# A change to a kernel

A Trainium2 kernel in raw Bass. Each change is traced through the code before it is run; then its result is given, and at the end why.

## The inputs

From the reference program:

~~~python
D_MODEL = 1024
BATCH = 1
SEQ = 512
DEPTH = 1
NSA_HEADS = 8
NSA_GROUPS = 2
HEADS_PER_GROUP = NSA_HEADS // NSA_GROUPS
HEAD_DIM = 64
NSA_WIDTH = NSA_HEADS * HEAD_DIM
KV_WIDTH = NSA_GROUPS * HEAD_DIM
CMP_BLOCK = 32
CMP_STRIDE = 16
CMP_HIDDEN = 256
SEL_BLOCK = 64
SEL_TOPK = 16
WINDOW = 512
Q_BLOCK = 64
ROPE_THETA = 10000.0
FORCED_SCORE = 1.0e4
NEG = -1.0e30
S5_WIDTH = D_MODEL // 2
S5_GROUP = 16
S5_GROUPS = S5_WIDTH // S5_GROUP
S5_STATE = 64
DT_MIN = 1.0e-3
DT_MAX = 1.0e-1
N_BRANCHES = 2
RMS_EPS = 1.0e-6
D_IN = NSA_WIDTH + 6 * KV_WIDTH + 3 * NSA_HEADS + NSA_WIDTH + 2 * S5_WIDTH + N_BRANCHES * D_MODEL
kernel_name = "hybrid_nsa_s5_gated_block"
~~~

The reference program's inputs, by name, type and shape:

~~~text
x: float32 [1, 512, 1024]
norm_g: float32 [1, 1024]
w_in: float32 [1, 1024, 4888]
cmp_pos_k: float32 [1, 32, 64]
cmp_pos_v: float32 [1, 32, 64]
cmp_w1_k: float32 [1, 2048, 256]
cmp_w2_k: float32 [1, 256, 64]
cmp_w1_v: float32 [1, 2048, 256]
cmp_w2_v: float32 [1, 256, 64]
s5_lam_re: float32 [1, 32, 64]
s5_lam_im: float32 [1, 32, 64]
s5_log_dt: float32 [1, 32]
s5_b_re: float32 [1, 32, 64, 16]
s5_b_im: float32 [1, 32, 64, 16]
s5_c_re: float32 [1, 32, 16, 64]
s5_c_im: float32 [1, 32, 16, 64]
s5_d: float32 [1, 512]
w_glu: float32 [1, 512, 512]
b_glu: float32 [1, 512]
w_proj_nsa: float32 [1, 512, 1024]
w_proj_s5: float32 [1, 512, 1024]
w_out: float32 [1, 1024, 1024]
final_g: float32 [1024]
~~~

## The kernel

This version passes the check below. Parts that the changes do not touch are left out, as marked.

~~~python
from contextlib import ExitStack
import concourse.bass as bass
from concourse import mybir
F32 = mybir.dt.float32
F32R = mybir.dt.float32r
ALU = mybir.AluOpType
ACT = mybir.ActivationFunctionType
AX_X = mybir.AxisListType.X
P = 128
T, D = 512, 1024
NT = T // P
KT = D // P
HEADS, GROUPS, DH = 8, 2, 64
HPG = HEADS // GROUPS
NC = 32
S5W = 512
SG, SC, SN = 32, 16, 64
CH = 4
NCH = T // CH
RUN, NRUN = 8, NCH // 8
RUN2 = 4
GP = SG // 2
EPS = 1.0e-6
BIG = 1.0e30
TWO_PI = 6.283185307179586
MAGIC = 12582912.0
PI_A, PI_B = 6.28125, 0.0019340515136718750
PI_C = TWO_PI - PI_A - PI_B
COL = dict(q=0, kc=512, vc=640, ksl=768, vsl=896, kwi=1024, vwi=1152, gl=1280, gn=1304, u=1816, gs=2328,
           mga=2840, mgb=3864)
VAL_N = 2 * P + 3 * HEADS
NRAW, NSPLIT = 3, 2
BLK = 1024
def weight_blocks():
    b = [(f"u{t}", 1) for t in range(4)] + [(f"q{t}", 1) for t in range(4)]
    b += [(n, 1) for n in ("ksl", "kwi", "kc", "vc", "val0", "val1", "val2")]
    b += [(f"w1k{i}", 0) for i in range(4)] + [(f"w1v{i}", 0) for i in range(4)]
    b += [(n, 1) for n in ("gs0", "gs1", "gs2", "gs3", "gn0", "gn1", "glu0", "gn2", "glu1", "gn3")]
    for dp in range(4):
        b += [(f"pb{dp}", 1), (f"mgb{2 * dp}", 1), (f"mgb{2 * dp + 1}", 1)]
        b += [(f"pa{dp}", 1), (f"mga{2 * dp}", 1), (f"mga{2 * dp + 1}", 1)]
    b += [(f"wo{q}_{h}", 1) for q in range(4) for h in range(2)]
    return b
F_LOW_AFTER = ["gn2", "glu1", "gn3", "pb0"]
O_LOW_AFTER = ["gn2", "gn3", "mgb0", "mgb1"]
def two_tiles(step, steps):
    k = steps.index(step)
    return 2 * k, 2 * k + 1
TILE_SETS = ((3,), (0, 1), (2,))
def attention_steps():
    return [(r, b, tiles) for r in range(HPG) for b in range(2) for tiles in TILE_SETS]
def width(tiles):
    return sum(P * (i + 1) for i in tiles)
def tile_offsets(tiles):
    return [(i, width(tiles[:k])) for k, i in enumerate(tiles)]
VAL_KT = [(0, 3), (3, 6), (6, 8)]
FILL = dict(gn0=(0, 3), gn1=(5, 8), glu0=(10, 11), glu1=(12, 13), gn2=(15, 18), glu2=(19, 20), glu3=(21, 22), gn3=(24, 26))
def fill_pieces():
    at = {}
    for job, (s0, s1) in FILL.items():
        n = 4 if job[:3] == "glu" else KT
        cuts = [n * k // (s1 - s0 + 1) for k in range(s1 - s0 + 2)]
        for k in range(s1 - s0 + 1):
            at[s0 + k] = (job, cuts[k], cuts[k + 1])
    return at
D_TERM_AT, GELU_AT, Z_SPLIT_AT = (4, 5), (5, 6), (6, 7)
LAG = 3
def bank_plan():
    uses, reads, jobs = [0] * 8, [0] * 8, {}
    def use(job, bank, nreads=1, nfills=1):
        before = reads[bank]
        uses[bank] += nfills
        reads[bank] += nreads
        jobs[job] = (bank, before, uses[bank], reads[bank])
    ring = [0]
    def pj(job, nreads=1, banks=tuple(range(8))):
        use(job, banks[ring[0] % len(banks)], nreads)
        ring[0] += 1
# ... lines 79 to 84 left out
        pj(f"CT{r}", 3)
    for t in range(1, 4):
        pj(f"u{t}")
    for t in range(4):
        pj(f"q{t}", 8)
    for n in ("ksl", "kwi"):
        pj(n, 5)
    for m in range(4):
        pj(f"WT{m}")
    pj("KR")
    pj("kc", 8)
    pj("TT0")
    pj("TT1")
    pj("vc", 8)
    for m in range(8):
        pj(f"S{m}")
    for i in range(NT):
        pj(f"V{i}", 2)
    for n in ("HK", "HV", "HT"):
        pj(n)
    pj("KCMP", GROUPS)
    pj("VCMP", 4)
    for t in range(4):
        pj(f"gs{t}")
    for m in range(2):
        pj(f"SCC{m}", 2)
    for m in range(8):
        pj(f"Y{m}")
    for g in range(GROUPS):
        pj(f"PET{g}")
    steps = attention_steps()
    NS = len(steps)
    for s in range(NS + LAG + 1):
        w = s - LAG
        if s < NS:
            for g in range(GROUPS):
                use(f"S{g}_{s}", 2 * (s % 2) + g, len(steps[s][2]))
        if 0 <= w < NS:
            for g in range(GROUPS):
                use(f"PT{g}_{w}", 4 + g)
        if w >= 1 and (w - 1) % 6 == 0:
            use(f"O{(w - 1) // 6}", 6, nfills=0)
        for job in FILL:
# ... lines 128 to 138 left out
def build_program(nc, a, out):
# ... lines 140 to 148 left out
    NS = len(steps)
    pieces = fill_pieces()
    rows_before = [2 * sum(len(t) for _, _, t in steps[:s]) for s in range(NS + 1)]
    J = bank_plan()
    ctx = ExitStack()
    with ctx:
        def sb(name, shape, dt=F32):
            return ctx.enter_context(nc.sbuf_tensor(name, shape, dt))
        def shared(name, size, *sets):
            made = {}
            for tensors in sets:
                with ExitStack() as once:
                    for n, shape, dt in tensors:
                        made[n] = once.enter_context(nc.sbuf_tensor(n, shape, dt))
            sb(name, [P, size])
            return made
        hT_hi = sb("hT_hi", [P, KT, T], F32R)
        hT_lo = sb("hT_lo", [P, KT, T], F32R)
        raw = sb("raw", [P, NRAW, BLK])
# ... lines 168 to 186 left out
        flat_k, flat_v, peT, e_cmp = (m[n] for n in ("flat_k", "flat_v", "peT", "e_cmp"))
# ... lines 188 to 198 left out
        b_rows, E, WT, prob, m_hi = m["b_rows"], (m["E_re"], m["E_nim"]), m["WT"], m["prob"], m["m_hi"]
        m = shared("room_3", 2 * GP * (RUN + 1) * NRUN,
                   [("X", [P, 2, GP, RUN + 1, NRUN], F32)],
                   [("z_hi", [P, 4, T], F32R), ("z_lo", [P, 4, T], F32R)],
                   [("m_lo", [P, KT, T], F32R)])
        X, z_hi, z_lo, m_lo = m["X"], m["z_hi"], m["z_lo"], m["m_lo"]
        m = shared("room_4", 4096,
                   [("rows", [P, 7, P], F32), ("dt_in", [P, 2], F32)],
                   [("TT", [P, GP, CH, SC], F32), ("sx_a", [P, 1024], F32), ("sx_b", [P, 1024], F32)],
                   [("yT", [P, 4, T], F32)],
                   [("f_hi", [P, 4, T], F32R), ("f_lo", [P, 4, T], F32R)])
        par_rows, dt_in = m["rows"], m["dt_in"]
        TT, sx_a, sx_b, yT, f_hi, f_lo = (m[n] for n in ("TT", "sx_a", "sx_b", "yT", "f_hi", "f_lo"))
        m = shared("room_t", 2048, [("rope", [P, 4, T], F32)], [("z", [P, 4, T], F32)])
        rope, z = m["rope"], m["z"]
        m = shared("room_m", 2048, [("swapped", [P, 4, T], F32)], [("sg_s5", [P, 4, T], F32)])
        swapped, sg_s5 = m["swapped"], m["sg_s5"]
        m = shared("room_5", 640, [("KR", [P, GP, SC], F32), ("shift", [P, CH - 1, P], F32)],
                   [("hidn", [GROUPS * NC, 2, 256], F32)])
        KR, shift, hidn = m["KR"], m["shift"], m["hidn"]
        m = shared("room_6", 512, [("CS", [P, SG, SC], F32)], [("v_blk", [P, GROUPS, HPG * DH], F32)])
        CS, v_blk = m["CS"], m["v_blk"]
        causal = sb("causal", [P, T])
        ident = sb("ident", [P, P])
        CT = sb("CT", [P, 2, GP, SC])
        s5p = sb("s5p", [P, 15, GP])
        pcol = sb("pcol", [P, 88])
        pos = pcol[:, 48:80].rearrange("p (r k) -> p r k", r=2)
        d_col, bias_glu = pcol[:, 80:84], pcol[:, 84:88]
        pw = sb("pw", [P, 2, CH, GP])
        pq = sb("pq", [P, 2, RUN, GP])
        ps = sb("ps", [P, 2, RUN2, GP])
        pwt = sb("pwt", [P, 2, CH, GP])
        hid = sb("hid", [P, 2, 2, GROUPS * NC])
        w2 = sb("w2", [P, 2, 2, DH])
        kcT = sb("kcT", [P, GROUPS, NC])
        cmask = sb("cmask", [P, 2, NT, NC])
        gate = sb("gate", [P, NT, HEADS, 3])
        nmax_c = sb("nmax_c", [P, NT, HEADS])
# ... lines 238 to 246 left out
        bank = [ctx.enter_context(nc.psum_tensor(f"bank{i}", [P, 512], F32)) for i in range(8)]
        def sem(name):
            return ctx.enter_context(nc.semaphore(name))
# ... lines 250 to 255 left out
        hi_done, lo_done, part_used = (sem(n) for n in ("w_hi_done", "w_lo_done", "w_part_used"))
# ... lines 257 to 264 left out
        qr_done, kr_done, gate_done, flat_zero, vz_done = (sem(n) for n in (
            "q_roped", "k_roped", "gates_done", "flat_zeroed", "v_blk_zeroed"))
# ... lines 267 to 276 left out
        u_scr = nc.dram_tensor("u_scratch", (S5W, CH, NCH), F32, kind="Internal").ap()
        y_scr = nc.dram_tensor("y_scratch", (S5W, CH, NCH), F32, kind="Internal").ap()
        def bk(job):
            return bank[J[job][0]]
        def open_bank(eng, job):
            b, before, _, _ = J[job]
            if before:
                eng.wait_ge(drained[b], before)
        def fill(ins, job):
            ins.then_inc(filled[J[job][0]], 1)
        def wait_fill(eng, job):
            b, _, fills, _ = J[job]
            eng.wait_ge(filled[b], fills)
        def drain(ins, job):
            ins.then_inc(drained[J[job][0]], 1)
        def wait_drained(eng, job):
            b, _, _, reads = J[job]
            eng.wait_ge(drained[b], reads)
# ... lines 295 to 311 left out
        def wait_used(eng, name):
            if last_job(name) is None:
                eng.wait_ge(part_used, part_at[name])
            else:
                wait_fill(eng, last_job(name))
        raw_count, count = {}, [0] * NRAW
        for k, (n, _) in enumerate(blocks):
            count[k % NRAW] += 32 if n[:3] == "val" or n[:2] in ("gn", "pa") else 16
            raw_count[n] = count[k % NRAW]
        def slot(name):
            return split_at[name] % NSPLIT
        def block_source(name):
# ... lines 324 to 343 left out
            return w[:, :, COL[base] + P * n:COL[base] + P * n + P], (KT, P)
        def view(buf, s, dims):
            return buf[:, s, 0:dims[0] * dims[1]].rearrange("p (k n) -> p k n", n=dims[1])
        def wdims(name):
            return block_source(name)[1]
# ... lines 349 to 351 left out
        def _(sp):
            for i in range(NT):
                sp.dma_start(x_sb[:, i, :], a["x"][0, P * i:P * i + P, :]).then_inc(x_in[i], 16)
            def u_to_scratch():
                for t in range(4):
                    wait_drained(sp, f"u{t}")
                    sp.dma_start(u_scr[P * t:P * t + P], u_perm[:, t]).then_inc(u_out, 16)
            def u_from_scratch():
                sp.wait_ge(u_out, 64)
                for m in range(4):
                    wait_drained(sp, f"WT{m}")
                wait_drained(sp, "KR")
                by_pos = u_scr.rearrange("(q r c) s k -> r s c q k", r=2, c=SC)
                for par in range(2):
                    for e in range(CH):
                        row = SN * par + SC * e
                        sp.dma_start(U_sh[row:row + SC], by_pos[par, CH - 1 - e]).then_inc(u_in, 16)
            def y_through_scratch():
                for m in range(8):
                    wait_drained(sp, f"Y{m}")
                by_pos = y_scr.rearrange("(q r c) s k -> r s c q k", r=2, c=SC)
                for par in range(2):
                    for j in range(CH):
                        row = SN * par + SC * j
                        sp.dma_start(by_pos[par, j], Y_sb[row:row + SC]).then_inc(y_out, 16)
                sp.wait_ge(y_out, 16 * 2 * CH)
                sp.dma_start(yT[:, :, :], y_scr.rearrange("(t p) s k -> p t (s k)", p=P)).then_inc(y_in, 16)
            def load(dst, src, s):
                sp.dma_start(dst, src).then_inc(s, 16)
            def small_loads():
                for r, n in enumerate(("s5_c_re", "s5_c_im")):
                    load(c_nat[:, r], a[n][0].rearrange("g c p -> (g c) p").rearrange("(t q) p -> q t p", q=P), c_in)
                load(shift[:, :, :], a["shift"], consts_in)
                load(rope[:, :, :], a["rope"], consts_in)
                load(causal[:, :], a["causal"], consts_in)
                load(cmask[:, :, :, :], a["cmask"], consts_in)
                for r, n in enumerate("kv"):
                    load(w2[:, r], a["cmp_w2_" + n][0].rearrange("(h p) d -> p h d", p=P), cmp_in)
            for k, (name, split) in enumerate(blocks):
# ... lines 391 to 403 left out
                elif name[:2] == "gn":
                    c = COL["gn"] + DH * int(name[2])
                    w = a["w_in"][0].rearrange("(kt p) n -> p kt n", p=P)
                    for g in range(GROUPS):
                        sp.dma_start(dst[:, :, DH * g:DH * g + DH],
                                     w[:, :, c + HPG * DH * g:c + HPG * DH * g + DH]).then_inc(full, 16)
                elif name[:2] == "pa":
                    c = 256 * int(name[2])
# ... lines 412 to 431 left out
        def _(pl):
            pl.wait_ge(dt_row_in, 16)
            nc.gpsimd.tensor_copy(par_rows[0:GP, 2, :].rearrange("p (r n) -> p r n", r=2),
                                  dt_in[0:GP, :].unsqueeze(2).broadcast_to((GP, 2, SN))).then_inc(dt_spread, 1)
            nc.gpsimd.memset(flat_k[:, :, :, NC - 1:NC], 0.0).then_inc(flat_zero, 1)
            nc.gpsimd.memset(kcT[:, :, :], 0.0).then_inc(kc_zero, 1)
            nc.gpsimd.memset(flat_v[:, :, :, NC - 1:NC], 0.0).then_inc(flat_zero, 1)
            def low_part(lo, whole, hi, tiles, ready, signal):
                for t in tiles:
                    pl.wait_ge(ready, t + 1)
                    nc.gpsimd.tensor_tensor(lo[:, t, :], whole[:, t, :], hi[:, t, :].bitcast(F32),
                                            ALU.subtract).then_inc(signal, 1)
# ... lines 444 to 462 left out
        def _(ac):
            ac.dma_start(ident[:, :], a["ident"]).then_inc(ident_in, 16)
            ac.dma_start(dt_in[0:GP, :], a["s5_log_dt"][0].rearrange("(q r) -> q r", r=2)).then_inc(dt_row_in, 16)
            for r, n in enumerate(("s5_lam_re", "s5_lam_im")):
# ... lines 467 to 474 left out
            def split_hi(j):
                name = split_names[j]
                dims, k = wdims(name), block_at[name]
                ac.wait_ge(raw_full[k % NRAW], raw_count[name])
                if j >= NSPLIT:
                    wait_used(ac, split_names[j - NSPLIT])
                nc.scalar.activation(view(w_hi, j % NSPLIT, dims), view(raw, k % NRAW, dims), ACT.Copy)\
                    .then_inc(hi_done, 1)
            def after(name):
                if split_at[name] + NSPLIT < len(split_names):
                    split_hi(split_at[name] + NSPLIT)
            def evacuate(job, dst, src, func=ACT.Copy, **kw):
                wait_fill(ac, job)
                drain(nc.scalar.activation(dst, src, func, **kw), job)
# ... lines 489 to 511 left out
            for t in range(4):
                evacuate(f"u{t}", u_perm[:, t].rearrange("p s (j m) -> p s j m", m=NRUN),
                         bk(f"u{t}")[:, :].rearrange("p (m j s) -> p s j m", s=CH, j=RUN))
                after(f"u{t}")
            for t in range(4):
                g = t // 2
                for half in range(2):
                    evacuate(f"q{t}", qn[DH * g:DH * g + DH, 2 * (t % 2) + half, :],
                             bk(f"q{t}")[DH * half:DH * half + DH, :], scale=-0.125)
                after(f"q{t}")
            after("ksl")
            after("kwi")
            for m in range(4):
                evacuate(f"WT{m}", WT[:, 4 * m:4 * m + 4, :].rearrange("p a b -> p (a b)"), bk(f"WT{m}")[:, :])
            evacuate("KR", KR[:, :, :].rearrange("p a b -> p (a b)"), bk("KR")[:, 0:GP * SC])
            after("kc")
            for k in range(2):
                evacuate(f"TT{k}", TT[:, :, 2 * k:2 * k + 2, :].rearrange("p g j c -> p j g c"),
                         bk(f"TT{k}")[:, :].rearrange("p (j g c) -> p j g c", j=2, c=SC))
            after("vc")
            for m in range(8):
                ri, quarter = m % 2, m // 2
                evacuate(f"S{m}", X[:, ri, 4 * quarter:4 * quarter + 4, 1:RUN + 1, :].rearrange("p q j m -> p q (j m)"),
                         bk(f"S{m}")[:, :].rearrange("p (q k) -> p q k", k=NCH))
            after("val0")
            for i in range(NT):
                evacuate(f"V{i}", v_tok[:, i].rearrange("p b c -> p (b c)"), bk(f"V{i}")[:, 0:2 * P])
                evacuate(f"V{i}", gate[:, i].rearrange("p h b -> p (h b)"), bk(f"V{i}")[:, 2 * P:VAL_N], ACT.Tanh, scale=0.5)
            for r, n in enumerate(("HK", "HV")):
                evacuate(n, hidn[:, r, :], bk(n)[0:GROUPS * NC, 0:256], ACT.Gelu_apprx_tanh)
            after("val1")
            after("val2")
            evacuate("HT", hid[:, :, :, :].rearrange("p r h n -> p (r h n)"), bk("HT")[:, 0:256])
            ac.wait_ge(kc_zero, 1)
            for g in range(GROUPS):
                rows = slice(DH * g, DH * g + DH)
                evacuate("KCMP", kcT[rows, g, :], bk("KCMP")[rows, 0:NC])
            ac.wait_ge(kr_done, 2)
            for t in range(4):
                evacuate(f"gs{t}", sg_s5[:, t, :], bk(f"gs{t}")[:, :], ACT.Silu)
                after(f"gs{t}")
            for m in range(2):
                ac.wait_ge(cs_done, m + 1)
                e = e_cmp[:, 2 * m:2 * m + 2]
                nc.scalar.activation(e, e, ACT.Exp, scale=-1.0).then_inc(ce_done, 1)
            for m in range(8):
                evacuate(f"Y{m}", Y_sb[:, 2 * m:2 * m + 2, :].rearrange("p a b -> p (a b)"), bk(f"Y{m}")[:, 0:2 * NCH])
            for g in range(GROUPS):
                evacuate(f"PET{g}", peT[:, g].rearrange("p i q -> p (i q)"), bk(f"PET{g}")[:, :])
            tanh_user = [None]
            def tanh_free(user):
                if tanh_user[0]:
                    wait_drained(ac, tanh_user[0])
                tanh_user[0] = user
            def fill_part(job):
                kind, t = job[:-1], int(job[-1])
                wait_fill(ac, job)
                tanh_free(job)
                bias = half_bias[:, t:t + 1] if kind == "glu" else 0.0
                nc.scalar.activation(tmp[:, 0, :], bk(job)[:, :], ACT.Tanh, scale=0.5, bias=bias).then_inc(th_done, 1)
                if kind != "glu":
                    after(job)
                elif t % 2:
                    after(f"glu{t // 2}")
            def copy_probs(w):
                n = width(steps[w][2])
                if w >= 2:
                    ac.wait_ge(pv_done, 2 * (w - 1))
                evacuate(f"PT1_{w}", probT[:, 2 * (w % 2) + 1, 0:n], bk(f"PT1_{w}")[:, 0:n])
            ac.wait_ge(bias_done, 1)
            for s in range(NS + LAG + 1):
# ... lines 583 to 592 left out
                if s in GELU_AT:
                    for t in two_tiles(s, GELU_AT):
                        ac.wait_ge(yd_done, t + 1)
                        nc.scalar.activation(z[:, t, :].rearrange("p (m j s) -> p s j m", s=CH, j=RUN),
                                             yT[:, t, :].rearrange("p (s j m) -> p s j m", j=RUN, m=NRUN),
                                             ACT.Gelu_apprx_tanh).then_inc(z_done, 1)
                if s in pieces and s == FILL[pieces[s][0]][1]:
                    fill_part(pieces[s][0])
# ... lines 601 to 629 left out
        def _(pe):
            def mm3(dst, w, x, first, last):
                nc.tensor.matmul(dst, w[0], x[1], start=first, stop=False, skip_group_check=True)
                nc.tensor.matmul(dst, w[1], x[0], start=False, stop=False, skip_group_check=True)
                return nc.tensor.matmul(dst, w[0], x[0], start=False, stop=last, skip_group_check=True)
            def weights(name):
                pe.wait_ge(lo_done, split_at[name] + 1)
                dims = wdims(name)
                return [view(w, slot(name), dims) for w in (w_hi, w_lo)]
            def hT(kt, cols=slice(0, T)):
                return hT_hi[:, kt, cols], hT_lo[:, kt, cols]
            def channel_major(job, name, wait_hT=False, kts=(0, KT)):
                w = weights(name)
                if kts[0] == 0:
                    open_bank(pe, job)
                for kt in range(*kts):
                    if wait_hT:
                        wait_drained(pe, f"xT{kt}")
                    ins = mm3(bk(job)[:, :], [v[:, kt, :] for v in w], hT(kt), kt == 0, kt == KT - 1)
                if kts[1] == KT:
                    fill(ins, job)
            def half_block(job, name, x, cols, kts=(0, 4)):
                w = weights(name)
                if kts[0] == 0:
                    open_bank(pe, job)
                for kt in range(*kts):
                    ins = mm3(bk(job)[:, :], [v[:, kt, cols:cols + P] for v in w], [v[:, kt, :] for v in x], kt == 0, kt == 3)
                if kts[1] == 4:
                    fill(ins, job)
            def four_transposes(job, sources):
                open_bank(pe, job)
                for n, src in enumerate(sources):
                    ins = nc.tensor.transpose(bk(job)[:, P * n:P * n + P], src, ident[:, :])
                fill(ins, job)
# ... lines 664 to 676 left out
            fill(ins, "PAR")
            channel_major("u0", "u0", wait_hT=True)
            pe.wait_ge(b_in, 16 * 2)
            open_bank(pe, "B")
# ... lines 681 to 703 left out
            fill(ins, "KR")
            channel_major("kc", "kc")
            pe.wait_ge(consts_in, 16 * 4)
            wait_drained(pe, "KR")
            for k in range(2):
                open_bank(pe, f"TT{k}")
                for jj in range(2):
                    j = 2 * k + jj
                    down = shift[:, j, :] if j < CH - 1 else ident[:, :]
                    ins = nc.tensor.matmul(bk(f"TT{k}")[:, 256 * jj:256 * jj + 256], down,
                                           KR[:, :, :].rearrange("p g c -> p (g c)"), start=True, stop=True,
                                           skip_group_check=True)
                fill(ins, f"TT{k}")
            channel_major("vc", "vc")
            pe.wait_ge(u_in, 16 * 2 * CH)
            for m in range(4):
                wait_drained(pe, f"WT{m}")
            for m in range(8):
                ri, quarter = m % 2, m // 2
                open_bank(pe, f"S{m}")
                for k in range(4):
                    gp = 4 * quarter + k
                    for par in range(2):
                        rows = slice(SN * par, SN * par + SN)
                        ins = nc.tensor.matmul(bk(f"S{m}")[rows, NCH * k:NCH * k + NCH],
                                               WT[rows, gp, SN * ri:SN * ri + SN], U_sh[rows, gp, :],
                                               start=True, stop=True, skip_group_check=True)
                fill(ins, f"S{m}")
            for n in range(3):
                w = weights(f"val{n}")
                k0, k1 = VAL_KT[n]
                for i in range(NT):
                    if n == 0:
                        open_bank(pe, f"V{i}")
                    for kt in range(k0, k1):
                        ins = mm3(bk(f"V{i}")[:, 0:VAL_N], hT(kt, slice(P * i, P * i + P)), [v[:, kt - k0, :] for v in w],
                                  kt == 0, kt == KT - 1)
                    if n == 2:
                        fill(ins, f"V{i}")
                if n < 2:
                    ins.then_inc(part_used, 1)
            pe.wait_ge(flat_zero, 2)
            for r, (n, flat) in enumerate((("k", flat_k), ("v", flat_v))):
                job = "H" + n.upper()
                wait_drained(pe, {"k": "kc", "v": "vc"}[n])
                open_bank(pe, job)
                for i in range(4):
                    k = block_at[f"w1{n}{i}"]
                    pe.wait_ge(raw_full[k % NRAW], raw_count[f"w1{n}{i}"])
                    w1 = view(raw, k % NRAW, (4, 256))
                    for kk in range(4):
                        ins = nc.tensor.matmul(bk(job)[0:GROUPS * NC, 0:256], flat[:, 4 * i + kk].rearrange("p g n -> p (g n)"),
                                               w1[:, kk, :], start=(i == 0 and kk == 0), stop=(i == 3 and kk == 3))
                    if i < 3:
                        ins.then_inc(part_used, 1)
                fill(ins, job)
            wait_drained(pe, "HK")
            wait_drained(pe, "HV")
            open_bank(pe, "HT")
            for r in range(2):
                for half in range(2):
                    c = 64 * (2 * r + half)
                    ins = nc.tensor.transpose(bk("HT")[:, c:c + 64], hidn[:, r, P * half:P * half + P], ident[0:64, 0:64])
            fill(ins, "HT")
            pe.wait_ge(cmp_in, 16 * 2)
            wait_drained(pe, "HT")
            open_bank(pe, "KCMP")
            for g in range(GROUPS):
                for half in range(2):
                    ins = nc.tensor.matmul(bk("KCMP")[DH * g:DH * g + DH, 0:NC], w2[:, 0, half, :],
                                           hid[:, 0, half, NC * g:NC * g + NC], start=(half == 0), stop=(half == 1))
            fill(ins, "KCMP")
            open_bank(pe, "VCMP")
            for r in range(HPG):
                for g in range(GROUPS):
                    for half in range(2):
                        ins = nc.tensor.matmul(bk("VCMP")[NC * r:NC * r + NC, DH * g:DH * g + DH],
                                               hid[:, 1, half, NC * g:NC * g + NC], w2[:, 1, half, :],
                                               start=(half == 0), stop=(half == 1))
            fill(ins, "VCMP")
            for t in range(4):
                channel_major(f"gs{t}", f"gs{t}")
            wait_drained(pe, "KCMP")
            for t in range(4):
                wait_drained(pe, f"q{t}")
            for m in range(2):
                open_bank(pe, f"SCC{m}")
                for ii in range(2):
                    i = 2 * m + ii
                    for r in range(HPG):
                        c = (ii * HPG + r) * GROUPS * NC
                        ins = nc.tensor.matmul(bk(f"SCC{m}")[:, c:c + GROUPS * NC], qn[:, r, P * i:P * i + P],
                                               kcT[:, :, :].rearrange("p g c -> p (g c)"), start=True, stop=True,
                                               skip_group_check=True)
                fill(ins, f"SCC{m}")
            wait_drained(pe, "TT0")
            wait_drained(pe, "TT1")
            pe.wait_ge(scan_done, 1)
            pe.wait_ge(e_built, 1)
            for m in range(8):
                open_bank(pe, f"Y{m}")
                for k in range(2):
                    gp = 2 * m + k
                    halves = [(slice(SN * par, SN * par + SN), bk(f"Y{m}")[SN * par:SN * par + SN, NCH * k:NCH * k + NCH])
                              for par in range(2)]
                    for rows, dst in halves:
                        nc.tensor.matmul(dst, TT[rows, gp].rearrange("p j c -> p (j c)"), U_sh[rows, gp, :],
                                         start=True, stop=False, skip_group_check=True)
                    for ri in range(2):
                        for rows, dst in halves:
# ... lines 814 to 822 left out
            def scores(s):
                r, b, tiles = steps[s]
                for g in range(GROUPS):
                    open_bank(pe, f"S{g}_{s}")
                for i, c in tile_offsets(tiles):
                    n = P * (i + 1)
                    for g in range(GROUPS):
                        rows = slice(DH * g, DH * g + DH)
                        ins = nc.tensor.matmul(bk(f"S{g}_{s}")[:, c:c + n], qr[rows, r, P * i:P * i + P],
                                               kr[rows, b, 0:n], start=True, stop=True, skip_group_check=True)
                        if i == tiles[-1]:
                            fill(ins, f"S{g}_{s}")
            def blocks_of(tiles):
                return [(kt, [(i, c) for i, c in tile_offsets(tiles) if i >= kt]) for kt in range(tiles[-1] + 1)]
# ... lines 837 to 870 left out
            pe.wait_ge(qr_done, 8)
            pe.wait_ge(kr_done, 2)
            for i in range(NT):
                wait_drained(pe, f"V{i}")
# ... lines 875 to 901 left out
            for q in range(4):
                for h in range(2):
                    w = weights(f"wo{q}_{h}")
                    for m in range(2):
# ... lines 906 to 908 left out
                        for ii in range(2):
                            i = 2 * m + ii
                            for kk in range(4):
                                kt = 4 * h + kk
                                pe.wait_ge(m_split, kt + 1) if q == 0 and m == 0 and ii == 0 else None
                                x = [v[:, kt, P * i:P * i + P] for v in (m_hi, m_lo)]
                                ins = mm3(bk(job)[:, 256 * ii:256 * ii + 256], x, [v[:, kk, :] for v in w],
# ... lines 916 to 918 left out
                    if h == 0:
                        ins.then_inc(part_used, 1)
        @block.vector
        def _(ve):
            V = nc.vector
            chain = [0]
            def link(ins):
                chain[0] += 1
                ins.then_inc(dve, 1)
                ve.wait_ge(dve, chain[0])
            def tt(o, x, y, op):
                link(V.tensor_tensor(o, x, y, op))
            def ts(o, x, s1, s2, op0, op1=None):
                link(V.tensor_scalar(o, x, s1, s2, op0, op1) if op1 is not None else V.tensor_scalar(o, x, s1, None, op0))
            def stt(o, x, s, y, op0, op1):
                link(V.scalar_tensor_tensor(out=o, in0=x, scalar=s, in1=y, op0=op0, op1=op1))
            MUL, ADD, SUB = ALU.mult, ALU.add, ALU.subtract
            def variance(signal, i0, i1):
                V.tensor_scalar(rms[:, 1, i0:i1], rms[:, 0, i0:i1], 1.0 / D, EPS, MUL, ADD).then_inc(signal, 1)
            def inverse_root(signal_sqrt, count, i0, i1, signal):
                var, root, inv, t = (rms[:, n, i0:i1] for n in (1, 2, 3, 4))
                ve.wait_ge(signal_sqrt, count)
                link(V.reciprocal(inv, root))
                tt(t, inv, inv, MUL)
                tt(t, t, var, MUL)
                ts(t, t, -0.5, 1.5, MUL, ADD)
                V.tensor_tensor(inv, inv, t, MUL).then_inc(signal, 1)
                ve.wait_ge(signal, count)
# ... lines 947 to 997 left out
            def per_channel(v):
                return v.unsqueeze(2).broadcast_to((P, GP, SC))
# ... lines 1000 to 1002 left out
            for o, (z0, z1), op in ((bb[:, 0], (ZRE, ZIM), SUB), (bb[:, 1], (ZIM, ZRE), ADD)):
                drain(V.tensor_tensor(ta, b_re, per_channel(z0), MUL), "B")
                ins = V.tensor_tensor(tb, b_im, per_channel(z1), MUL)
                drain(ins, "B")
                ve.wait_ge(drained[J["B"][0]], J["B"][1] + (2 if op is SUB else 4))
                tt(o, ta, tb, op)
            def powers(dst, base_re, base_im, count):
# ... lines 1010 to 1023 left out
            def products(n, re, im, cross):
                shape = (P, GP, n, SC)
                pr, pi = (pw[:, r, 0:n].rearrange("p k q -> p q k").unsqueeze(3).broadcast_to(shape) for r in range(2))
                xr, xi = (v.unsqueeze(2).broadcast_to(shape) for v in (re, im))
                pa, pb = pr_a[:, :, 0:n, :], pr_b[:, :, 0:n, :]
                link(V.tensor_tensor(pa, pr, xi if cross else xr, MUL))
                link(V.tensor_tensor(pb, pi, xr if cross else xi, MUL))
                return pa, pb
            w4 = W[:, :, :, :].rearrange("p (q r) e c -> p r q e c", r=2)
            for ri in range(2):
# ... lines 1034 to 1036 left out
                for par in range(2):
                    rows = slice(SN * par, SN * par + SN)
                    V.tensor_tensor(w4[SN * ri:SN * ri + SN, par, :, 1:CH, :], pa[rows], pb[rows],
                                    ADD if ri else SUB).then_inc(w_built, 1)
                ve.wait_ge(w_built, 2 * ri + 2)
            pa, pb = products(CH, CT[:, 0], CT[:, 1], False)
# ... lines 1043 to 1064 left out
            for b, job in enumerate(("ksl", "kwi")):
# ... lines 1066 to 1071 left out
                wait_drained(ve, job)
                V.tensor_tensor(kr[:, b, :], kr[:, b, :], swapped[:, b, :], ADD).then_inc(kr_done, 1)
            powers(pq, pw[:, 0, CH - 1], pw[:, 1, CH - 1], RUN)
            powers(ps, pq[:, 0, RUN - 1], pq[:, 1, RUN - 1], RUN2)
            V.tensor_scalar(half_bias[:, :], bias_glu[:, :], 0.5, None, MUL).then_inc(bias_done, 1)
            for r, (job, flat) in enumerate((("kc", flat_k), ("vc", flat_v))):
                wait_fill(ve, job)
                for jp in range(2):
                    to = slice(DH * jp, DH * jp + DH)
                    for g in range(GROUPS):
                        src = bk(job)[DH * g:DH * g + DH, :].rearrange("p (n k j) -> p j k n", k=8, j=2)
                        for kh in range(2):
# ... lines 1084 to 1086 left out
                            drain(ins, job)
            wait_drained(ve, "vc")
            for m in range(8):
                wait_drained(ve, f"S{m}")
            def per_group(v, width):
                return v.unsqueeze(1).unsqueeze(3).broadcast_to((P, 2, GP, width))
            def step(dst, src, power, width):
                n = 2 * GP * width
                ta, tb = (t[:, 0:n].rearrange("p (r b c) -> p r b c", r=2, b=GP) for t in (sx_a, sx_b))
                tt(ta, src, per_group(power[0], width), MUL)
                tt(tb, src, per_group(power[1], width), MUL)
                tt(dst, dst, ta, ADD)
                tt(dst[:, 0], dst[:, 0], tb[:, 1], SUB)
                tt(dst[:, 1], dst[:, 1], tb[:, 0], ADD)
# ... lines 1101 to 1139 left out
            for r in range(HPG):
                rows = slice(NC * r, NC * r + NC)
                drain(V.tensor_copy(v_blk[rows, :, DH * r:DH * r + DH],
                                    bk("VCMP")[rows, 0:GROUPS * DH].rearrange("p (g d) -> p g d", g=GROUPS)), "VCMP")
            wait_fill(ve, "HV")
            for m in range(2):
                job = f"SCC{m}"
# ... lines 1147 to 1155 left out
                link(V.tensor_reduce(low, e, AX_X, ALU.min))
                V.tensor_tensor(e, e, low.unsqueeze(3).broadcast_to((P, 2, HEADS, NC)), SUB).then_inc(cs_done, 1)
            for m in range(2):
                tiles = slice(2 * m, 2 * m + 2)
# ... lines 1160 to 1167 left out
            V.tensor_tensor(e_cmp[:, :, :, :], e_cmp[:, :, :, :],
                            coef_c[:, :, :].unsqueeze(3).broadcast_to((P, NT, HEADS, NC)), MUL).then_inc(cm_done, 1)
            def fill_part(n, job):
                kind, t = job[:-1], int(job[-1])
# ... lines 1172 to 1174 left out
                if kind == "glu":
                    drain(V.scalar_tensor_tensor(out=z[:, t, :], in0=tmp[:, 0, :], scalar=1.0, in1=z[:, t, :],
                                                 op0=ADD, op1=MUL), job)
                    wait_drained(ve, job)
                    wait_drained(ve, f"gs{t}")
                    stt(z[:, t, :], z[:, t, :], 2.0, sg_s5[:, t, :], MUL, MUL)
                    V.tensor_copy(f_hi[:, t, :], z[:, t, :]).then_inc(fhi_done, 1)
# ... lines 1182 to 1184 left out
            def gate_pair(c):
                job = f"O{c}"
                ve.wait_ge(pv_done, 12 * (c + 1))
                wait_drained(ve, f"gn{c}")
                if c > 0:
                    ve.wait_ge(oT_split, c)
                drain(V.tensor_tensor(tmp[:, 1, :], bk(job)[:, :], sg_nsa[:, c % 2, :], MUL), job)
                wait_drained(ve, job)
                V.tensor_copy(oT_hi[:, c, :], tmp[:, 1, :]).then_inc(ohi_done, 1)
            for m in range(8):
                wait_fill(ve, f"Y{m}")
            ve.wait_ge(kr_done, 2)
            fills = 0
            def masked(s, g):
                job = f"S{g}_{s}"
                wait_fill(ve, job)
                for k, (i, c) in enumerate(tile_offsets(steps[s][2])):
                    n = P * (i + 1)
                    drain(V.tensor_tensor_reduce(prob[:, s % 4, g, c:c + n], bk(job)[:, c:c + n], causal[:, T - n:T], 1.0,
                                                 3.0e38, ADD, ALU.min, nmax[:, s % 4, g, k:k + 1]), job)
            def copy_probs(w):
                n = width(steps[w][2])
                wait_fill(ve, f"PT0_{w}")
                if w >= 2:
                    ve.wait_ge(pv_done, 2 * (w - 1))
                drain(V.tensor_copy(probT[:, 2 * (w % 2), 0:n], bk(f"PT0_{w}")[:, 0:n]), f"PT0_{w}")
            def normalise(s):
                r, b, tiles = steps[s]
                ve.wait_ge(e_done, rows_before[s + 1])
                n = len(tiles)
                link(V.reciprocal(coef[:, s % 4, :, 0:n], den[:, s % 4, :, 0:n]))
                for g in range(GROUPS):
                    for k, (i, c) in enumerate(tile_offsets(tiles)):
                        pi = prob[:, s % 4, g, c:c + P * (i + 1)]
                        V.tensor_scalar(pi, pi, coef[:, s % 4, g, k:k + 1], gate[:, i, HPG * g + r, 1 + b:2 + b], MUL, MUL)\
                         .then_inc(p_done, 1)
# ... lines 1221 to 1267 left out
            def residual(q, m):
                job = f"W{q}_{m}"
                wait_fill(ve, job)
                r2 = r_sb[:, 2 * m:2 * m + 2, 256 * q:256 * q + 256]
                V.scalar_tensor_tensor(out=r2, in0=bk(job)[:, :].rearrange("p (i c) -> p i c", i=2), scalar=0.125,
                                       in1=r2, op0=MUL, op1=ADD).then_inc(r_done, 1)
            def times_gain(q, tiles):
                r = r_sb[:, tiles, 256 * q:256 * q + 256]
                n = tiles.stop - tiles.start
                V.tensor_tensor(r, r, gfin[:, 256 * q:256 * q + 256].unsqueeze(1).broadcast_to((P, n, 256)), MUL)\
                 .then_inc(rg_done, 1)
# ... lines 1279 to 1296 left out
def shape_constants():
    import numpy as np
    f = np.float32
    half = DH // 2
# ... lines 1301 to 1303 left out
    cos2, sin2 = np.tile(cos, (4, 1)), np.tile(np.concatenate([sin, -sin]), (2, 1))
# ... lines 1305 to 1316 left out
_INS = ["x", "norm_g", "w_in", "cmp_pos_k", "cmp_pos_v", "cmp_w1_k", "cmp_w2_k", "cmp_w1_v", "cmp_w2_v", "s5_lam_re",
        "s5_lam_im", "s5_log_dt", "s5_b_re", "s5_b_im", "s5_c_re", "s5_c_im", "s5_d", "w_glu", "b_glu", "w_proj_nsa",
        "w_proj_s5", "w_out", "final_g"]
def kernel(**inputs):
# ... lines 1321 to 1326 left out
    for name, v in given.items():
        v = np.ascontiguousarray(v)
        arrays[f"in_{name}"] = v
        args[name] = nc.dram_tensor(f"in_{name}", v.shape, mybir.dt.from_np(v.dtype), kind="ExternalInput").ap()
    out = nc.dram_tensor("out_0", (1, T, D), F32, kind="ExternalOutput").ap()
# ... lines 1332 to 1335 left out
~~~

## The check

Each version is built for the chip and then run in the instruction-level simulator with its race detector on. The run must end, and the outputs must be finite and agree with the reference within bounds. A version can fail by a data race, a semaphore race, a deadlock, NaN or inf, wrong values, a read of memory that it has not written, or a refusal by the build. The simulator fills memory that was never written with NaN and refuses most reads of bytes that still belong to an earlier tile.

## Change 1, to the kernel above

~~~diff
--- before.py
+++ after.py
@@ -33,9 +33,10 @@
 BLK = 1024
 def weight_blocks():
     b = [(f"u{t}", 1) for t in range(4)] + [(f"q{t}", 1) for t in range(4)]
-    b += [(n, 1) for n in ("ksl", "kwi", "kc", "vc", "val0", "val1", "val2")]
-    b += [(f"w1k{i}", 0) for i in range(4)] + [(f"w1v{i}", 0) for i in range(4)]
-    b += [(n, 1) for n in ("gs0", "gs1", "gs2", "gs3", "gn0", "gn1", "glu0", "gn2", "glu1", "gn3")]
+    b += [(n, 1) for n in ("ksl", "kwi", "kc", "vc")]
+    for i, n in enumerate(("val0", "val1", "val2", "gs0")):
+        b += [(n, 1), (f"w1k{i}", 0), (f"w1v{i}", 0)]
+    b += [(n, 1) for n in ( "gs1", "gs2", "gs3", "gn0", "gn1", "glu0", "gn2", "glu1", "gn3")]
     for dp in range(4):
         b += [(f"pb{dp}", 1), (f"mgb{2 * dp}", 1), (f"mgb{2 * dp + 1}", 1)]
         b += [(f"pa{dp}", 1), (f"mga{2 * dp}", 1), (f"mga{2 * dp + 1}", 1)]
@@ -100,11 +101,11 @@
         pj(f"S{m}")
     for i in range(NT):
         pj(f"V{i}", 2)
-    for n in ("HK", "HV", "HT"):
+    for n in ("HK", "HV", "gs0", "HT", "gs1"):
         pj(n)
     pj("KCMP", GROUPS)
     pj("VCMP", 4)
-    for t in range(4):
+    for t in range(2, 4):
         pj(f"gs{t}")
     for m in range(2):
         pj(f"SCC{m}", 2)
@@ -214,7 +215,7 @@
         m = shared("room_m", 2048, [("swapped", [P, 4, T], F32)], [("sg_s5", [P, 4, T], F32)])
         swapped, sg_s5 = m["swapped"], m["sg_s5"]
         m = shared("room_5", 640, [("KR", [P, GP, SC], F32), ("shift", [P, CH - 1, P], F32)],
-                   [("hidn", [GROUPS * NC, 2, 256], F32)])
+                   [("hidn", [P, 256], F32)])
         KR, shift, hidn = m["KR"], m["shift"], m["hidn"]
         m = shared("room_6", 512, [("CS", [P, SG, SC], F32)], [("v_blk", [P, GROUPS, HPG * DH], F32)])
         CS, v_blk = m["CS"], m["v_blk"]
@@ -537,19 +538,24 @@
             for i in range(NT):
                 evacuate(f"V{i}", v_tok[:, i].rearrange("p b c -> p (b c)"), bk(f"V{i}")[:, 0:2 * P])
                 evacuate(f"V{i}", gate[:, i].rearrange("p h b -> p (h b)"), bk(f"V{i}")[:, 2 * P:VAL_N], ACT.Tanh, scale=0.5)
-            for r, n in enumerate(("HK", "HV")):
-                evacuate(n, hidn[:, r, :], bk(n)[0:GROUPS * NC, 0:256], ACT.Gelu_apprx_tanh)
             after("val1")
             after("val2")
+            ac.wait_ge(kr_done, 2)
+            def gate_s5(t):
+                evacuate(f"gs{t}", sg_s5[:, t, :], bk(f"gs{t}")[:, :], ACT.Silu)
+                after(f"gs{t}")
+            gate_s5(0)
+            for r, n in enumerate(("HK", "HV")):
+                rows = slice(SN * r, SN * r + SN)
+                evacuate(n, hidn[rows, :], bk(n)[rows, 0:256], ACT.Gelu_apprx_tanh)
             evacuate("HT", hid[:, :, :, :].rearrange("p r h n -> p (r h n)"), bk("HT")[:, 0:256])
+            gate_s5(1)
             ac.wait_ge(kc_zero, 1)
             for g in range(GROUPS):
                 rows = slice(DH * g, DH * g + DH)
                 evacuate("KCMP", kcT[rows, g, :], bk("KCMP")[rows, 0:NC])
-            ac.wait_ge(kr_done, 2)
-            for t in range(4):
-                evacuate(f"gs{t}", sg_s5[:, t, :], bk(f"gs{t}")[:, :], ACT.Silu)
-                after(f"gs{t}")
+            gate_s5(2)
+            gate_s5(3)
             for m in range(2):
                 ac.wait_ge(cs_done, m + 1)
                 e = e_cmp[:, 2 * m:2 * m + 2]
@@ -729,7 +735,7 @@
                                                WT[rows, gp, SN * ri:SN * ri + SN], U_sh[rows, gp, :],
                                                start=True, stop=True, skip_group_check=True)
                 fill(ins, f"S{m}")
-            for n in range(3):
+            def token_values(n):
                 w = weights(f"val{n}")
                 k0, k1 = VAL_KT[n]
                 for i in range(NT):
@@ -742,47 +748,61 @@
                         fill(ins, f"V{i}")
                 if n < 2:
                     ins.then_inc(part_used, 1)
-            pe.wait_ge(flat_zero, 2)
-            for r, (n, flat) in enumerate((("k", flat_k), ("v", flat_v))):
-                job = "H" + n.upper()
-                wait_drained(pe, {"k": "kc", "v": "vc"}[n])
-                open_bank(pe, job)
-                for i in range(4):
+            def compress(i):
+                pair = (("k", "HK", flat_k), ("v", "HV", flat_v))
+                if i == 0:
+                    pe.wait_ge(flat_zero, 2)
+                    for n, job, _ in pair:
+                        wait_drained(pe, n + "c" if n == "v" else "kc")
+                        open_bank(pe, job)
+                w1 = {}
+                for n, _, _ in pair:
                     k = block_at[f"w1{n}{i}"]
                     pe.wait_ge(raw_full[k % NRAW], raw_count[f"w1{n}{i}"])
-                    w1 = view(raw, k % NRAW, (4, 256))
-                    for kk in range(4):
-                        ins = nc.tensor.matmul(bk(job)[0:GROUPS * NC, 0:256], flat[:, 4 * i + kk].rearrange("p g n -> p (g n)"),
-                                               w1[:, kk, :], start=(i == 0 and kk == 0), stop=(i == 3 and kk == 3))
-                    if i < 3:
-                        ins.then_inc(part_used, 1)
-                fill(ins, job)
+                    w1[n] = view(raw, k % NRAW, (4, 256))
+                for kk in range(4):
+                    for r, (n, job, flat) in enumerate(pair):
+                        ins = nc.tensor.matmul(bk(job)[SN * r:SN * r + SN, 0:256], flat[:, 4 * i + kk].rearrange("p g n -> p (g n)"),
+                                               w1[n][:, kk, :], start=(i == 0 and kk == 0), stop=(i == 3 and kk == 3),
+                                               skip_group_check=True)
+                        if kk == 3 and i < 3:
+                            ins.then_inc(part_used, 1)
+                        elif kk == 3:
+                            fill(ins, job)
+            for n in range(3):
+                token_values(n)
+                compress(n)
+            channel_major("gs0", "gs0")
+            compress(3)
+            channel_major("gs1", "gs1")
             wait_drained(pe, "HK")
             wait_drained(pe, "HV")
             open_bank(pe, "HT")
-            for r in range(2):
-                for half in range(2):
+            for half in range(2):
+                for r in range(2):
                     c = 64 * (2 * r + half)
-                    ins = nc.tensor.transpose(bk("HT")[:, c:c + 64], hidn[:, r, P * half:P * half + P], ident[0:64, 0:64])
+                    rows = slice(SN * r, SN * r + SN)
+                    ins = nc.tensor.transpose(bk("HT")[:, c:c + 64], hidn[rows, P * half:P * half + P], ident[rows, rows])
             fill(ins, "HT")
+            channel_major("gs2", "gs2")
             pe.wait_ge(cmp_in, 16 * 2)
             wait_drained(pe, "HT")
             open_bank(pe, "KCMP")
-            for g in range(GROUPS):
-                for half in range(2):
+            for half in range(2):
+                for g in range(GROUPS):
                     ins = nc.tensor.matmul(bk("KCMP")[DH * g:DH * g + DH, 0:NC], w2[:, 0, half, :],
-                                           hid[:, 0, half, NC * g:NC * g + NC], start=(half == 0), stop=(half == 1))
+                                           hid[:, 0, half, NC * g:NC * g + NC], start=(half == 0), stop=(half == 1),
+                                           skip_group_check=True)
             fill(ins, "KCMP")
             open_bank(pe, "VCMP")
-            for r in range(HPG):
+            for half in range(2):
                 for g in range(GROUPS):
-                    for half in range(2):
+                    for r in range(HPG):
                         ins = nc.tensor.matmul(bk("VCMP")[NC * r:NC * r + NC, DH * g:DH * g + DH],
                                                hid[:, 1, half, NC * g:NC * g + NC], w2[:, 1, half, :],
-                                               start=(half == 0), stop=(half == 1))
+                                               start=(half == 0), stop=(half == 1), skip_group_check=True)
             fill(ins, "VCMP")
-            for t in range(4):
-                channel_major(f"gs{t}", f"gs{t}")
+            channel_major("gs3", "gs3")
             wait_drained(pe, "KCMP")
             for t in range(4):
                 wait_drained(pe, f"q{t}")
~~~

### Trace

1. Hunks in order.
   - `weight_blocks`: order becomes val0, w1k0, w1v0, val1, w1k1, w1v1, val2, w1k2, w1v2, gs0, w1k3, w1v3, gs1. This moves raw slots and `part_used` positions.
   - `bank_plan`: ring order becomes HK, HV, gs0, HT, gs1, KCMP, VCMP, gs2, gs3.
   - `hidn`: `[64, 2, 256]` becomes `[P, 256]` in room_5.
   - ACT: gs evacuations are interleaved with HK/HV, HT and KCMP. HV moves to partitions 64-127.
   - PE: `token_values`, `compress`, and gs blocks in between. HT transposes, KCMP and VCMP now loop with `half` outermost.

2. Raw slots. Indices are val0 12, w1k0 13, w1v0 14, val1 15, w1k1 16, w1v1 17, val2 18, w1k2 19, w1v2 20, gs0 21, w1k3 22, w1v3 23, gs1 24, gs2 25, gs3 26. With `NRAW` 3, the val and gs0 blocks use slot 0, w1k slot 1, w1v slot 2. Each w1 pair occupies two different slots, so both can be resident when `compress(i)` waits for both. `last_job` and the table `part_at` are left out or partly left out. The printed increments on PE come as val0, w1k0, w1v0, val1, w1k1, w1v1, w1k2, w1v2, the block order with val2, w1k3 and w1v3 ended by fills. A table that follows block order agrees.

3. Can ACT and PE block each other? After the S evacuations, `after("val0")` splits val2 (`split_at` two further on). Its load sits behind w1k1 and w1v1, which need w1k0 and w1v0 released by `compress(0)`. PE reaches `compress(0)` after val0, needing the flats from DVE, `flat_zero` and two banks. val1 was already split by `after("vc")`, so PE proceeds to val1 and val2. After the V evacuations, `after("val1")` splits gs0 and `after("val2")` splits gs1. The gs1 load is behind w1k3 and w1v3, which need `compress(2)`, and PE runs that before gs0.

4. Middle and last trips. `gate_s5(0)` evacuates gs0, then splits gs2 (index 25, slot 1), whose load needs w1k3 used. PE issues `compress(3)` directly after gs0 without waiting for that ACT step. gs3 (slot 2) needs w1v3, ended by the HV fill. PE then runs gs1 and waits for HK and HV, which ACT evacuates before HT. HT, gs1, KCMP, gs2, gs3 on ACT meet PE's gs1, HT, gs2, KCMP, VCMP, gs3. No cycle is seen.

5. Banks. Call the bank of S0 b. Then V0-V3 take b to b+3, HK b+4, HV b+5, gs0 b+6, HT b+7, gs1 b, KCMP b+1, VCMP b+2, gs2 b+3, gs3 b+4. PE issues gs2 before KCMP although the plan lists it after, but they hold different banks. HK opens after S4 and HV after S5, both drained before `after("val0")`. gs3 opens after HK is drained, SCC0 after HV and SCC1 after gs0. Per-bank fill order is the planned order.

6. `hidn` now covers 256 words per partition, the bytes of `KR` (16*16 words) on all partitions. The readers of KR are the TT matmuls on PE, issued before the HK and HV fills that ACT waits for. The skill's TensorE page says matmuls complete in program order, so the fill orders those reads. `hidn[rows]` for v lies on partitions 64-127, as does `bk("HV")[rows]`, written there by `compress`. No lane crossing occurs. `ident[rows, rows]` is the lower-right identity block, which is correct.

7. `sg_s5` shares room_m with `swapped`. `gate_s5(0)` runs after `ac.wait_ge(kr_done, 2)`, which comes after DVE's last printed read of `swapped`. That guard moved together with the write.

8. HK and HV accumulation. Both groups are interleaved over kk, but HK is in bank b+4 and HV in b+5, each with a single `start` at i=0, kk=0. Neither clears the other's bits.

9. HT. For half 0, r=0 contracts over partitions 0-63 and r=1 over 64-127, both writing all four quadrants of one bank. Can they overlap? The Trainium skill's PSUM page states that TensorE writes from different row tiles into one bank × quadrant can collide, and queue order does not prevent that. No wait separates the two transposes. This is a real hazard on the chip. Whether the race detector models two TensorE writes this way is not settled by the printed code. The data themselves are not accumulated, so bit clearing does no harm here.

10. KCMP. Order is (half 0, g 0), (half 0, g 1), (half 1, g 0), (half 1, g 1). Outputs are rows 0-63 for g=0 and 64-127 for g=1, which are quadrants 0-1 and 2-3. The `start` of g=1 clears only quadrants 2-3. The second halves find their bits set and add. This closes on the row slices.

11. VCMP. Output is `[NC * r:NC * r + NC, DH * g:DH * g + DH]`: quadrant r, columns 64g to 64g+63. Now `half` is outermost, then g, then r. For quadrant 0:
   - half 0, g 0, `start=True`: bits of the bank in quadrant 0 cleared, columns 0-63 written and their bits set.
   - half 0, g 1, `start=True`: is the clear limited to columns 64-127? The skill's PSUM page says a first matmul clears bits over the whole 2 KiB bank in the quadrants it writes. So columns 0-63 lose their bits, data kept.
   - half 1, g 0, `start=False`: bits of columns 0-63 are clear, so the product overwrites instead of adding.
   - half 1, g 1: bits of columns 64-127 are set, so it adds properly.
   
   The same happens for r = 1, 2, 3 in their quadrants. Group 0 of VCMP therefore holds only hidden units 128-255; units 0-127 are lost. In the earlier loop, `half` was innermost, so each g finished before the next `start`. `skip_group_check=True` removes the group check's objection to the open groups.

12. Does the loss reach the output? DVE copies `bk("VCMP")[rows, 0:GROUPS * DH]` into `v_blk`, for both groups and all four heads. Values stay finite, and every head of group 0 takes its compressed-attention values from half the hidden sum.

13. Weighing. Slot, semaphore and bank order close. The VCMP bit clear is certain on every schedule and gives finite, wrong compressed values for group 0. The HT row-tile overlap comes earlier in the program but is only possible, depending on timing and on what the detector models. The forecast is wrong values, with a PSUM conflict at HT as the second candidate.

Verdict before the run: it gives wrong values (chance of passing: 4 in 100).

### Result

The version failed with a data race.

~~~text
PsumBankConflict: PSUM bank conflict (core 0): PE WRITE(bank6) and the earlier PE WRITE(bank6) both use PSUM bank 6, partitions 0-31, and nothing orders them: the earlier instruction is PE instruction #660 and engine PE is only synchronized with PE instructions through #635. PSUM collision: two Tensor Engine matmuls from different row tiles (stationary operands at SBUF partitions 0 and 64, tiling mode 64x128) write the same PSUM bank quadrant (partitions 0-127 and 0-127) without ordering. The PE array runs different row tiles of one tiling mode concurrently; on trn2 this is NRT error 1004 (PSUM_COLLISION) at 4 or more fp32 columns per matmul and silently wrong sums at 1-2 columns.
Prior Instruction I-1799 :  PE Matmult wait:S[bank6_drained]>=12 out=[dt.float32@bank6_set:[[512, 128], [1, 64]]] in=[dt.float32@ident_set:[[128, 64], [1, 64]], dt.float32@hidn_set:[[256, 64], [1, 128]]] start_tensor_calc=True stop_tensor_calc=True is_transpose=True tile_size=(64, 128) tile_position=(0, 0) 
Current Instruction I-1800 :  PE Matmult out=[dt.float32@bank6_set+128:[[512, 128], [1, 64]]] in=[dt.float32@ident_set+8256:[[128, 64], [1, 64]], dt.float32@hidn_set+16384:[[256, 64], [1, 128]]] start_tensor_calc=True stop_tensor_calc=True is_transpose=True tile_size=(64, 128) tile_position=(64, 0) 
~~~

## Trying a fix

Step 9 found this fault: in bank6, I-1799 at `tile_position=(0, 0)` and I-1800 at (64, 0) are the unordered `HT` transposes. One full-height transpose per half supplies a single row tile. Step 11's `VCMP` bit clear is mended too, by closing each `g` before the next start.

~~~diff
--- before.py
+++ after.py
@@ -549,5 +549,6 @@
                 rows = slice(SN * r, SN * r + SN)
                 evacuate(n, hidn[rows, :], bk(n)[rows, 0:256], ACT.Gelu_apprx_tanh)
-            evacuate("HT", hid[:, :, :, :].rearrange("p r h n -> p (r h n)"), bk("HT")[:, 0:256])
+            evacuate("HT", hid[:, :, :, :].rearrange("p r h n -> p h r n"),
+                     bk("HT")[:, 0:256].rearrange("p (h r n) -> p h r n", h=2, r=2))
             gate_s5(1)
             ac.wait_ge(kc_zero, 1)
@@ -780,8 +781,6 @@
             open_bank(pe, "HT")
             for half in range(2):
-                for r in range(2):
-                    c = 64 * (2 * r + half)
-                    rows = slice(SN * r, SN * r + SN)
-                    ins = nc.tensor.transpose(bk("HT")[:, c:c + 64], hidn[rows, P * half:P * half + P], ident[rows, rows])
+                cols = slice(P * half, P * half + P)
+                ins = nc.tensor.transpose(bk("HT")[:, cols], hidn[:, cols], ident[:, :])
             fill(ins, "HT")
             channel_major("gs2", "gs2")
@@ -796,6 +795,6 @@
             fill(ins, "KCMP")
             open_bank(pe, "VCMP")
-            for half in range(2):
-                for g in range(GROUPS):
+            for g in range(GROUPS):
+                for half in range(2):
                     for r in range(HPG):
                         ins = nc.tensor.matmul(bk("VCMP")[NC * r:NC * r + NC, DH * g:DH * g + DH],
~~~

Both `HT` transposes now contract over all 128 partitions, so no two row tiles meet. Their columns come out as (half, r, n), and the ACT copy permutes them into `hid`. In `VCMP` each quadrant finishes `g` 0 before the start of `g` 1; only bits are cleared then, not its data. Fill and drain counts stay. The risks are the permuted copy's access pattern and a fault in left-out loads or rooms; both look small. Chance of passing: 88 in 100.

The patched version passed the check.

The pass confirms that the one-row-tile `HT` with the permuted `hid` copy runs clean with correct values; the patched version was not run on a chip. The patch cures the fault. It gives up the two row tiles of `HT` and the outermost `half` of `VCMP`, and keeps `r` innermost there. No run tested the `VCMP` hunk alone, so its need rests on the bit rule. The printed code shows no other place to mend.

## Why change 1 failed

The deciding rule is in the Trainium skill's PSUM page: different row tiles of one tiling mode must not write one bank × quadrant at the same time, and software has to order them. Disjoint columns do not help. Before the change each transpose read `hidn[:, r, ...]` on partitions 0-63 with `ident[0:64, 0:64]`, so all four ran in one row tile, where queue order is enough.

A chip is exposed too: the page measured error 1004 for such writes at 4 or more fp32 columns, and each of these writes 64. This kernel on a chip was not run.

The trace in hindsight. Step 9 found the pair and called it a real hazard, but left open whether the check models it. Step 13 went wrong: it called the overlap "only possible, depending on timing and on what the detector models" and ranked it below `VCMP`, so the verdict named wrong values instead of the conflict. The check counts accesses that nothing orders, a bank conflict among them, and the printed loop has no wait between the two `rows` slices. `HT` also precedes `VCMP` in the PE stream, so it had to be met first.

Step 11's second fault holds by the PSUM page, but no run showed it: `HT` stopped the failing version first. The patched version does not have it, because its loops are g, half, r, and each sum closes before the next `start` in that quadrant. `KCMP` keeps `half` outermost and is sound, since its two groups write disjoint quadrants, as step 10 says. The slot and bank counts of steps 2 and 5 recount correctly.

To carry over. When a change moves the operands of transposes or matmuls to another start partition, list for each PSUM bank × quadrant the row tiles that write it. Two different row tiles of one tiling mode with no wait or explicit drain between them are a conflict even at disjoint columns, and it ranks ahead of a value error further down the queue.
